# A change to a kernel

A Trainium2 kernel in raw Bass for eight cores. Each change is traced through the code before it is run; then its result is given, and at the end why.

## The inputs

From the reference program:

~~~python
D_MODEL = 1024
BATCH = 32
SEQ = 2048
DEPTH = 1
DEC_BATCH = 32
DEC_SEQ = 16
PAST_LEN = 2048
CHUNK = 64
LRU_WIDTH = D_MODEL // 2
ATTN_WIDTH = D_MODEL - LRU_WIDTH
HEAD_DIM = 64
N_HEADS = ATTN_WIDTH // HEAD_DIM
N_LRU_BLOCKS = 8
LRU_BLOCK = LRU_WIDTH // N_LRU_BLOCKS
CONV_WIDTH = 4
LRU_C = 8.0
LEFT_CHUNKS = 8
BAND = (LEFT_CHUNKS + 1) * CHUNK
MAX_REL = 128
D_FF = ((8 * D_MODEL // 3 + 255) // 256) * 256
IN_COLS = 2 * LRU_WIDTH + 3 * ATTN_WIDTH
EPS = 1e-6
CACHE_ROWS = min(LEFT_CHUNKS * CHUNK, PAST_LEN)
def setup_inputs(seed: int = 0) -> dict:
    key = jax.random.key(seed)
    ks = jax.random.split(key, 24)
    f32 = jnp.float32
    def nrm(k, shape, s):
        return s * jax.random.normal(k, shape, f32)
    u = jax.random.uniform(ks[14], (DEPTH, LRU_WIDTH), f32, 0.9, 0.999)
    s = u ** (1.0 / LRU_C)
    lam = jnp.log(s) - jnp.log1p(-s)
    return {
        'x_prompt': nrm(ks[0], (BATCH, SEQ, D_MODEL), 1.0),
        'x_sample': nrm(ks[1], (DEC_BATCH, DEC_SEQ, D_MODEL), 1.0),
        'state_conv': nrm(ks[2], (DEPTH, DEC_BATCH, CONV_WIDTH - 1, LRU_WIDTH), 1.0),
        'state_lru': nrm(ks[3], (DEPTH, DEC_BATCH, LRU_WIDTH), 0.5),
        'cache_k': nrm(ks[4], (DEPTH, DEC_BATCH, CACHE_ROWS, N_HEADS, HEAD_DIM), 1.0),
        'cache_v': nrm(ks[5], (DEPTH, DEC_BATCH, CACHE_ROWS, N_HEADS, HEAD_DIM), 1.0),
        'norm_mix': 1.0 + nrm(ks[6], (DEPTH, D_MODEL), 0.05),
        'w_in': nrm(ks[7], (DEPTH, D_MODEL, IN_COLS), D_MODEL ** -0.5),
        'conv_w': nrm(ks[8], (DEPTH, CONV_WIDTH, LRU_WIDTH), CONV_WIDTH ** -0.5),
        'conv_b': nrm(ks[9], (DEPTH, LRU_WIDTH), 0.02),
        'lru_wa': nrm(ks[10], (DEPTH, N_LRU_BLOCKS, LRU_BLOCK, LRU_BLOCK), LRU_BLOCK ** -0.5),
        'lru_ba': nrm(ks[11], (DEPTH, LRU_WIDTH), 0.02),
        'lru_wx': nrm(ks[12], (DEPTH, N_LRU_BLOCKS, LRU_BLOCK, LRU_BLOCK), LRU_BLOCK ** -0.5),
        'lru_bx': nrm(ks[13], (DEPTH, LRU_WIDTH), 0.02),
        'lru_lambda': lam,
        'rel_bias': nrm(ks[15], (DEPTH, N_HEADS, 2 * MAX_REL + 1), 0.1),
        'norm_lru_out': 1.0 + nrm(ks[16], (DEPTH, LRU_WIDTH), 0.05),
        'norm_attn_out': 1.0 + nrm(ks[17], (DEPTH, ATTN_WIDTH), 0.05),
        'w_out': nrm(ks[18], (DEPTH, D_MODEL, D_MODEL), D_MODEL ** -0.5),
        'norm_ffn': 1.0 + nrm(ks[19], (DEPTH, D_MODEL), 0.05),
        'w_gate': nrm(ks[20], (DEPTH, D_MODEL, D_FF), D_MODEL ** -0.5),
        'w_up': nrm(ks[21], (DEPTH, D_MODEL, D_FF), D_MODEL ** -0.5),
        'w_down': nrm(ks[22], (DEPTH, D_FF, D_MODEL), D_FF ** -0.5),
        'norm_final': 1.0 + nrm(ks[23], (D_MODEL,), 0.05),
    }
~~~

## The kernel

This version passes the check below. Parts that the changes do not touch are left out, as marked.

~~~python
import numpy as np
from contextlib import ExitStack
import concourse.bass as bass
import concourse.mybir as mybir
from concourse.bass_utils import run_bass_kernel_spmd
F32 = mybir.dt.float32
BF16 = mybir.dt.bfloat16
AF = mybir.ActivationFunctionType
ALU = mybir.AluOpType
D = 1024
LW = 512
DFF = 2816
# ... lines 13 to 16 left out
NCD = dict(allow_slow_non_contiguous=True)
# ... lines 18 to 23 left out
B_GU = list(range(8, 19))
B_DN = list(range(19, 25))
NBLK = 25
NFW = 5
# ... lines 28 to 33 left out
def tiles_of(NSEQ, SEQ, NS, DSEQ):
    NT = SEQ // 512
    tiles = []
# ... lines 37 to 40 left out
    tiles.append(dict(kind="s", s=0, t=0, nb=1, nr=NS * DSEQ, ntok=NS * DSEQ, nseg=NS, L=DSEQ, last=True, row0=0,
                      woff=512, vblk=[4]))
# ... lines 43 to 56 left out
def rounds_of(T, NS):
# ... lines 58 to 61 left out
    for i, (m, hg, kb, fst, lst) in enumerate(us):
        if fst or len(out[-1]) == 3:
            out.append([])
        out[-1].append(i)
    return out + [[]]
def plan_of(T, NS):
    plan = [[] for _ in range(NSLOTS)]
    def put(s, *step):
        plan[s].append(step)
    prompt = T["kind"] == "p"
    for b in range(T["nb"]):
        put(11 + b, "sq1", b)
        put(12 + b, "xs1", b)
        put(14 + b, "t1", b)
    for i, m in enumerate(IN_ORDER[T["kind"]]):
        put(18 + i if prompt else 16 + i + 4 * (i >= 8), "in", m)
    for b in range(T["nb"]):
        put(34 + b if prompt else 24, "v", b)
        if T["last"]:
            put(19 + b if prompt else 24, "k", b)
    if prompt:
        for i in range(len(rounds_of(T, NS))):
            put(34 + i, "att", i)
        for m in range(4):
            put(39 + 4 * m, "sqA", m)
    else:
        for sq in range(NS):
            for half in range(2):
                put(25 + 7 * sq + half, "ckx", sq, half)
                put(26 + 7 * sq + half, "ck", sq, half)
            for i in range(4):
                put((28, 30, 31, 32)[i] + 7 * sq, "att", 4 * sq + i)
            put(29 + 7 * sq, "cv", sq, 0)
            put(30 + 7 * sq, "cv", sq, 1)
        put(54, "att", 4 * NS)
        put(55, "att", 4 * NS + 1)
        put(56, "sqA", 0)
    l = 0 if prompt else 10
    for pr in range(2):
        for q in range(2):
            c = 2 * pr + q
            put(l + (19, 29)[pr] + q, "conv", c)
            put(l + (21, 31)[pr] + q, "ucb", c)
            put(l + (21, 28)[pr] + q, "gelA", c)
            put(l + (23, 30)[pr] + q, "gelB", c)
            put(l + (24, 32)[pr] + q, "ga", c)
            put(l + (26, 34)[pr], "root", c)
# ... lines 109 to 114 stand in the diff
        put(s + 1, "yab", b)
        put(s + 2, "tA", b)
        put(s + 3, "o", b, 0)
        put(s + 4 if prompt else s + 3, "o", b, 1)
        put(s + 5, "sq2", b)
        put(s + 7, "xs2", b)
        put(s + 8, "t2", b)
    return plan
def build(NSEQ, SEQ, NS, DSEQ=16):
# ... lines 124 to 127 left out
    state_conv = dt("state_conv", [NS, 3, LW])
    state_lru = dt("state_lru", [NS, LW])
# ... lines 130 to 149 left out
    O = "ExternalOutput"
    y_prompt = dt("y_prompt", [NSEQ * SEQ, D], O)
    y_sample = dt("y_sample", [NS * DSEQ, D], O)
    prompt_conv = dt("prompt_conv", [NSEQ, 3, LW], O)
    prompt_lru = dt("prompt_lru", [NSEQ, LW], O)
    prompt_k = dt("prompt_k", [NSEQ, 512, 512], O)
    prompt_v = dt("prompt_v", [NSEQ, 512, 512], O)
    sample_conv = dt("sample_conv", [NS, 3, LW], O)
    sample_lru = dt("sample_lru", [NS, LW], O)
# ... lines 159 to 163 left out
    tiles = tiles_of(NSEQ, SEQ, NS, DSEQ)
    J = len(tiles)
    BLK, UN, GRP, KV, LAST = [0], [0], [0], [0], [0]
    for T in tiles:
        BLK.append(BLK[-1] + T["nb"])
        UN.append(UN[-1] + len(units_of(T, NS)))
# ... lines 170 to 175 stand in the diff
    mix = lambda p, s: plans[p][s] if p < J else []
    def chunk(j, s):
        return ("gu"[s % 2], s // 2) if s < 2 * NF else ("d", (s - 2 * NF) // 11, (s - 2 * NF) % 11)
    fturn, mturn, mpos, xturn, fn, mn, mlast = {}, {}, {}, {}, [0] * 4, [0] * 3, 0
# ... lines 180 to 190 left out
    for p in range(J + 2):
        for s in range(NSLOTS):
            now += 1
            if p >= 2 and s < tiles[p - 2]["nb"]:
                xturn["n3", p - 2, s] = len(xturn)
            if p < J and 5 <= s < 5 + tiles[p]["nb"]:
                xload_at[p, s - 5] = now
            if 1 <= p <= J:
                j, ck = p - 1, chunk(p - 1, s)
                if ck[0] in "gu":
                    take_f((ck[0], j, ck[1]), s % 4)
                    if ck[0] == "g":
                        f_loads.append([(j, "gu", ck[1]), ("u", j, ck[1]), now + 1])
                else:
                    if ck[2] == 0:
                        for b in range(tiles[j]["nb"]):
                            take_f(("d", j, ck[1], b), b)
                    if ck[2] % 2 == 0:
                        i = ck[2] // 2
                        f_loads.append([(j, "dn", ck[1], i), 10 * j + 5 * ck[1] + i + 1 if i < 5 else
                                        ("d", j, ck[1], tiles[j]["nb"] - 1), now + (1 if i < 5 else 0)])
            for step in mix(p, s):
                nbank = 3 if tiles[p]["kind"] == "p" else 2
                kind, a = step[0], step[1:]
                if kind in ("t1", "t2", "tA", "in", "v", "k", "ssl", "o", "ck"):
# ... lines 216 to 231 left out
                if kind == "o" and a == (0, 0):
                    for half in range(4):
                        m_loads.append([(p, "out", half), ("o", p, tiles[p]["nb"] - 1, 1)])
# ... lines 235 to 240 left out
    slot0 = xload_at[J - 1, 0] - 5
    order += [(slot0 + 5, -2, 0, ("state",))]
    for sq in range(NS):
        for half in range(2):
            order += [(slot0 + (28 + 7 * (sq - 1) + half if sq else 10), 2, half, ("ck", sq, half)),
                      (slot0 + (31 + 7 * (sq - 1) + half if sq else 10), 3, half, ("cv", sq, half))]
    order = [o[3] for o in sorted(order, key=lambda o: o[:3])]
    with ExitStack() as es:
        sb = lambda n, s, d=F32: es.enter_context(nc.sbuf_tensor(n, s, d))
        sem = lambda n: es.enter_context(nc.semaphore(n))
        fw = sb("fw", [128, NFW, 2048], BF16)
        mw = sb("mw", [128, NMW, 2048], BF16)
        X = sb("X", [128, 2, 4, D])
        actT = sb("actT", [128, 8, 512], BF16)
        ffnT = sb("ffnT", [128, 8, 512], BF16)
        hT = sb("hT", [128, NF, 512], BF16)
        tmp = sb("tmp", [128, 2, 4, 512])
        upre = sb("upre", [128, 4, 515])
        gbuf = sb("gbuf", [128, 4, 512])
        qT = sb("qT", [128, 8, 512], BF16)
        kT = sb("kT", [128, 4, 1024], BF16)
        vext = sb("vext", [128, 8, 8, 66], BF16)
        ucb = sb("ucb", [128, 2, 512], BF16)
        y2 = sb("y2", [128, 2, 512], BF16)
        pT = sb("pT", [128, 4, 512], BF16)
        ya = sb("ya", [128, 4, 512])
        yab = sb("yab", [128, 2, 512], BF16)
        xsb = sb("xsb", [128, 2, D], BF16)
        biasT = sb("biasT", [128, 3, 8, 128], BF16)
        biasN = sb("biasN", [64, 8, 64], BF16)
        scr = sb("scr", [128, 2, 512])
        gfin = sb("gfin", [128, D])
        gw = sb("gw", [128, 2, 4, 128], BF16)
        ident = sb("ident", [128, 128], BF16)
        ones = sb("ones", [128, 2], BF16)
# ... lines 276 to 282 stand in the diff
        psM = [pp("psM%d" % i) for i in range(3)]
        psO = pp("psO")
        CW = lambda j, c: cst[:, j * 4 + c: j * 4 + c + 1]
        CB = lambda c: cst[:, 16 + c: 17 + c]
# ... lines 287 to 294 left out
        with ExitStack() as es1:
# ... lines 296 to 302 left out
            u_misc, u_e0, u_e1, u_e2 = sem("u_misc"), sem("u_e0"), sem("u_e1"), sem("u_e2")
            u_stg, u_wsc = [sem("u_stg0"), sem("u_stg1")], [sem("u_wsc0"), sem("u_wsc1")]
            u_gst, u_mask, u_bn, u_id, u_half, u_lam, u_ext, u_b, u_cvt_act, u_cvt_dve = (
                sem("u_" + n) for n in ("gst", "mask", "bn", "id", "half", "lam", "ext", "b", "cvt_act", "cvt_dve"))
# ... lines 307 to 309 left out
            for blk in range(NBLK):
                n_stg[blk % 2] += 16 * (2 if blk in B_GU else 1)
                stg_at.append(n_stg[blk % 2])
                k = 1 if blk in B_DN else 4 if blk in B_OUT else 8
                parts.append(parts[-1] + k)
                act_at.append(sum(on_act(i) for i in range(parts[-1])))
                dve_at.append(parts[-1] - act_at[-1])
# ... lines 317 to 365 left out
            def _(sp):
                for gi, src in enumerate([norm_mix, norm_ffn]):
                    sp.dma_start(out=gains[:, gi, :], in_=src.rearrange("(k p) -> p k", p=128), **NCD).then_inc(u_misc, 16)
                sp.dma_start(out=gains[:, 2, 0:4], in_=norm_lru_out.rearrange("(k p) -> p k", p=128), **NCD).then_inc(u_misc, 16)
                sp.dma_start(out=gains[:, 2, 4:8], in_=norm_attn_out.rearrange("(k p) -> p k", p=128), **NCD).then_inc(u_misc, 16)
                sp.dma_start(out=cst[:, 0:16].rearrange("p (j c) -> p j c", j=4),
                             in_=conv_w.rearrange("j (c p) -> p j c", p=128), **NCD).then_inc(u_misc, 16)
                for col, src in [(16, conv_b), (20, lru_ba), (24, lru_bx), (36, lru_lambda)]:
                    sp.dma_start(out=cst[:, col:col + 4], in_=src.rearrange("(c p) -> p c", p=128), **NCD).then_inc(u_misc, 16)
                sp.dma_start(out=CBH, in_=bass.AP(tensor=rel_bias.tensor, offset=256, ap=[[0, 128], [257, 8]]),
                             **NCD).then_inc(u_misc, 16)
# ... lines 377 to 380 left out
                for g, src in enumerate([lru_wa, lru_wx]):
                    for n in range(8):
                        jj, hf = n // 2, n % 2
                        sp.dma_start(out=gst[hf * 64:(hf + 1) * 64, g, jj, hf * 64:(hf + 1) * 64],
                                     in_=src[n]).then_inc(u_misc, 16)
# ... lines 386 to 400 left out
                for blk in range(NBLK):
# ... lines 402 to 404 left out
                    for dst, src in sources(blk):
                        sp.dma_start(out=dst, in_=src).then_inc(u_stg[blk % 2], 16)
# ... lines 407 to 410 left out
            def _(g):
                g.memset(gst[:], 0.0).then_inc(u_gst, 1)
                g.memset(cst[:, 40:41], -0.5).then_inc(u_half, 1)
                g.memset(cst[:, 41:42], 0.5).then_inc(u_half, 1)
# ... lines 415 to 417 left out
                                base=0, channel_multiplier=1).then_inc(u_id, 1)
                g.memset(BNf[:], NEG).then_inc(u_bn, 1)
                g.memset(ones[:], 1.0).then_inc(u_half, 1)
                for blk in range(8):
# ... lines 422 to 427 stand in the diff
                g.memset(biasT[0:64, 0, :, 64:128], NEG).then_inc(u_mask, 1)
                g.wait_ge(u_b, 4)
                g.memset(biasT[64:128, 2, :, 0:64], NEG).then_inc(u_mask, 1)
                for blk in range(NBLK):
# ... lines 432 to 479 left out
                            a.activation(out=ov, in_=iv, func=AF.Copy,
                                         scale=1.0 if gain is None else gain).then_inc(u_cvt_act, 1)
        block = es.enter_context(nc.Block())
        s_f = [sem("f%d" % i) for i in range(NFW)]
# ... lines 484 to 492 stand in the diff
        m_filled = [sem("m_filled%d" % i) for i in range(3)]
        m_taken = [sem("m_taken%d" % i) for i in range(3)]
# ... lines 495 to 505 stand in the diff
        bank = lambda key: mturn[key][0]
        fbank = lambda key: fturn[key][0]
        V = lambda T, c, k: tmp[:, c % 2, k - 1, 0:T["ntok"]]
        yv = lambda c: gbuf[:, c, :].bitcast(BF16)[:, 0:512]
        def kvst(T, which, b):
            if which == "k":
                return ya[0:T["nr"], b, :]
            return upre[0:T["nr"], b, 3:515] if T["kind"] == "p" else ya[0:T["nr"], 3, :]
# ... lines 514 to 519 stand in the diff
            e.wait_ge(m_taken[mturn[key][0]], mturn[key][1] + 1)
        def wait_ffilled(e, key):
            e.wait_ge(f_filled[fturn[key][0]], fturn[key][1] + 1)
        def wait_ftaken(e, key):
# ... lines 524 to 533 left out
        def _(pe):
# ... lines 535 to 554 left out
            def feed_forward(j, s):
                T = tiles[j]
                nb, nr, TS, ck = T["nb"], T["nr"], slice(0, T["ntok"]), chunk(j, s)
                if ck[0] in "gu":
                    f = ck[1]
# ... lines 560 to 589 left out
            def project(p, T, m):
                TS = slice(0, T["ntok"])
# ... lines 592 to 612 left out
            def gates(p, T, c):
                TS = slice(0, T["ntok"])
# ... lines 615 to 619 left out
            def squares(p, T, pr):
                nr = T["nr"]
                pe.wait_ge(g_y2, 4 * p + 2 * pr + 2)
# ... lines 623 to 628 left out
            def scores(p, T, u):
                m, hg, kb, _, _ = units[p][u]
# ... lines 631 to 651 left out
            def values(p, T, u):
                m, hg, kb, fst, lst = units[p][u]
                if T["kind"] == "p":
                    nk, w, vb, o = 128, 128, (4 * T["t"] + m - 4 + kb) % 8, psO
                    if fst:
                        wait_taken(pe, ("v", p, m))
                        if GRP[p] + 2 * m + hg:
                            pe.wait_ge(d_fin, GRP[p] + 2 * m + hg)
                else:
                    nk, w, vb, o = 128 if m < NS else 64, 64, kb, (psO, psM[2])[hg]
                    if fst:
                        wait_taken(pe, ("v", p, 0))
                        pe.wait_ge(d_fin, GRP[p])
                        pe.wait_ge(m_taken[2], mn[2])
                    if m < NS:
                        pe.wait_ge(a_cv, 4 * m + kb + 1)
# ... lines 668 to 674 left out
            def attention(p, T, i):
# ... lines 676 to 682 left out
                for u in rounds[p][i]:
                    if T["kind"] == "s" and u % 8 == 0 and u < 8 * NS:
                        for half in range(2):
                            wait_taken(pe, ("ck", p, u // 8, half))
                    scores(p, T, u)
            def y_transposes(p, T, b):
                nr = T["nr"]
                pe.wait_ge(d_yab, BLK[p] + b + 1)
# ... lines 691 to 695 left out
            def out(p, T, b, half):
                nr = T["nr"]
                if b == 0 and half == 0:
                    pe.wait_ge(d_yl, 4 * p + 4)
# ... lines 700 to 711 left out
            for p in range(J + 1):
                for s in range(NSLOTS):
                    if p:
                        feed_forward(p - 1, s)
                    for kind, *a in mix(p, s):
# ... lines 717 to 727 left out
                        elif kind == "ck":
                            transposes(("ck", p, a[0], a[1]), d_ck, 2 * a[0] + a[1] + 1, 128)
# ... lines 730 to 735 left out
                        elif kind == "t2":
                            transposes(("t2", p, a[0]), d_xs2, BLK[p] + a[0] + 1, T["nr"])
        @block.scalar
        def _(a):
            def feed_forward(j, s):
                ck, TS = chunk(j, s), slice(0, tiles[j]["ntok"])
                if ck[0] == "g":
                    f = ck[1]
# ... lines 744 to 748 left out
            def square3(j, b):
                nr, q = tiles[j]["nr"], xturn["n3", j, b] % 2
# ... lines 751 to 753 left out
                a.activation(out=xsb[0:nr, q, :], in_=X[0:nr, j % 2, b, :], func=AF.Square,
                             accum_out=st[0:nr, SS3 + b:SS3 + b + 1]).then_inc(a_sq3, 1)
            def square1(p, T, b):
# ... lines 757 to 759 left out
                a.activation(out=xsb[0:nr, q, :], in_=X[0:nr, p % 2, b, :], func=AF.Square,
                             accum_out=st[0:nr, SS1 + b:SS1 + b + 1]).then_inc(a_sq1, 1)
            def evict(key, dst, n, nr, b):
                if b % 2 == 0:
                    t = bank(key)
                    wait_filled(a, key)
                    a.activation(out=dst[:, :, b * 128:b * 128 + nr], in_=bf8(t)[:, 0:n, 0:nr],
                                 func=AF.Copy).then_inc(m_taken[t], 1)
            def project(p, T, m):
                TS, c, t = slice(0, T["ntok"]), m % 4, bank(("in", p, m))
                wait_filled(a, ("in", p, m))
                if m < 4:
# ... lines 772 to 778 stand in the diff
                elif m < 8:
                    if p:
                        wait_filled(a, ("o", p - 1, tiles[p - 1]["nb"] - 1, 1))
                    a.activation(out=gbuf[:, c, TS], in_=psM[t][:, TS], func=AF.Copy).then_inc(m_taken[t], 1)
# ... lines 783 to 789 left out
            def rows(p, T, which, b):
                nr, t = T["nr"], bank((which, p, b))
                wait_filled(a, (which, p, b))
                if which == "v":
                    i = a.activation(out=vext[0:nr, T["vblk"][b], :, 0:64],
                                     in_=psM[t][0:nr, :].rearrange("p (h d) -> p h d", h=8), func=AF.Copy)
                    if not T["last"]:
                        i.then_inc(m_taken[t], 1)
                if T["last"]:
# ... lines 799 to 806 stand in the diff
                a.wait_ge(d_cv, 16 * p + 4 * c + 4)
                if c >= 2:
                    wait_filled(a, ("ga", p, c - 2, 1))
                a.activation(out=ucb[:, c % 2, TS], in_=V(T, c, 4), func=AF.Copy).then_inc(a_ucb, 1)
            def gelu_square(p, T, c):
                TS = slice(0, T["ntok"])
                wait_taken(a, ("in", p, 4 + c))
                if 4 * p + c - 1 > 0:
                    a.wait_ge(d_b, 4 * p + c - 1)
                a.activation(out=V(T, c, 1), in_=gbuf[:, c, TS], func=AF.Square).then_inc(a_gsq, 1)
            def gelu_tanh(p, T, c):
                a.wait_ge(g_g2, 4 * p + c + 1)
                a.activation(out=V(T, c, 1), in_=V(T, c, 1), func=AF.Tanh).then_inc(a_tg, 1)
            def gates(p, T, c):
                TS = slice(0, T["ntok"])
                tr, ti = bank(("ga", p, c, 0)), bank(("ga", p, c, 1))
                wait_filled(a, ("ga", p, c, 0))
                a.wait_ge(d_gl, 4 * p + c + 1)
# ... lines 825 to 827 left out
                if 4 * p + c - 1 > 0:
                    a.wait_ge(d_scan, 4 * p + c - 1)
# ... lines 830 to 838 left out
            def cached_keys(p, sq, half):
                t = bank(("ck", p, sq, half))
                wait_filled(a, ("ck", p, sq, half))
# ... lines 842 to 851 left out
            def exponentials(p, T, u):
# ... lines 853 to 858 left out
                else:
                    sv = psM[t][:].rearrange("p (j q) -> p j q", j=4)
                    pv = pT[:, U % 4, 0:256].rearrange("p (j q) -> p j q", j=4)
                    if m < NS:
                        a.wait_ge(g_z, u + 1)
# ... lines 864 to 869 left out
            def square_y(p, T, b):
                nr = T["nr"]
                a.wait_ge(d_fin, GRP[p] + 2 * b + 2)
                if BLK[p] + b >= 1:
                    a.wait_ge(a_sqA, BLK[p] + b)
                a.activation(out=yab[0:nr, b % 2, :], in_=ya[0:nr, b, :], func=AF.Square,
                             accum_out=st[0:nr, SSA + b:SSA + b + 1]).then_inc(a_sqA, 1)
            def square2(p, T, b):
# ... lines 878 to 881 left out
                a.activation(out=xsb[0:nr, q, :], in_=X[0:nr, p % 2, b, :], func=AF.Square,
                             accum_out=st[0:nr, SS2 + b:SS2 + b + 1]).then_inc(a_sq2, 1)
# ... lines 884 to 927 left out
        def _(v):
            def feed_forward(j, s):
                T, ck, TS = tiles[j], chunk(j, s), slice(0, tiles[j]["ntok"])
                nb, nr = T["nb"], T["nr"]
                if ck[0] == "u":
                    f = ck[1]
                    tg, tu, s0 = fbank(("g", j, f)), fbank(("u", j, f)), scr[:, f % 2, TS]
                    v.wait_ge(a_tanh, NF * j + f + 1)
                    v.scalar_tensor_tensor(out=s0, in0=s0, scalar=1.0, in1=psF[tg][:, TS], op0=ALU.add,
# ... lines 937 to 939 left out
                    v.scalar_tensor_tensor(out=hT[:, f, TS], in0=s0, scalar=0.5, in1=psF[tu][:, TS], op0=ALU.mult,
                                           op1=ALU.mult).then_inc(f_taken[tu], 1)
                elif ck[0] == "d" and ck[2] == 10:
                    half = ck[1]
# ... lines 944 to 948 left out
            def final(j, b):
                nr = tiles[j]["nr"]
                v.wait_ge(g_r3, BLK[j] + b + 1)
                v.scalar_tensor_tensor(out=X[0:nr, j % 2, b, :], in0=X[0:nr, j % 2, b, :], scalar=st[0:nr, R3 + b:R3 + b + 1],
                                       in1=gfin[0:nr, :], op0=ALU.mult, op1=ALU.mult).then_inc(d_y, 1)
            def scale(key, rcol, ready, at, done, par, nr, b):
                v.wait_ge(ready, at)
                v.tensor_scalar(out=xsb[0:nr, xturn[key] % 2, :], in0=X[0:nr, par, b, :],
                                scalar1=st[0:nr, rcol + b:rcol + b + 1], scalar2=None, op0=ALU.mult).then_inc(done, 1)
            def evict(key, dst, n, nr, b):
                if b % 2:
                    t = bank(key)
                    wait_filled(v, key)
                    v.tensor_copy(out=dst[:, :, b * 128:b * 128 + nr], in_=bf8(t)[:, 0:n, 0:nr]).then_inc(m_taken[t], 1)
            def conv(p, T, c):
                L = T["L"]
# ... lines 965 to 971 stand in the diff
                n = 16 * p + 4 * c
                v.tensor_scalar(out=V4, in0=uv(T, c)[:, :, 3:3 + L], scalar1=CW(3, c), scalar2=CB(c), op0=ALU.mult,
                                op1=ALU.add).then_inc(d_cv, 1)
                for i, k in enumerate((2, 1, 0)):
                    v.wait_ge(d_cv, n + i + 1)
                    v.scalar_tensor_tensor(out=V4, in0=uv(T, c)[:, :, k:k + L], scalar=CW(k, c), in1=V4, op0=ALU.mult,
                                           op1=ALU.add).then_inc(d_cv, 1)
            def gelu(p, T, c):
                TS = slice(0, T["ntok"])
                v.wait_ge(a_tg, 4 * p + c + 1)
                v.scalar_tensor_tensor(out=gbuf[:, c, TS], in0=V(T, c, 1), scalar=1.0, in1=gbuf[:, c, TS], op0=ALU.add,
                                       op1=ALU.mult).then_inc(d_gl, 1)
            def gate(p, T, c):
                wait_taken(v, ("ga", p, c, 1))
                v.wait_ge(d_cv, 16 * p + 4 * c + 4)
                v.scalar_tensor_tensor(out=V(T, c, 2), in0=V(T, c, 2), scalar=1.0, in1=V(T, c, 4), op0=ALU.add,
                                       op1=ALU.mult).then_inc(d_iu, 1)
            def scan(p, T, c):
                TS = slice(0, T["ntok"])
                V1, V2, V3, V4 = (V(T, c, k) for k in (1, 2, 3, 4))
                v.wait_ge(a_sqrt, 4 * p + c + 1)
                v.wait_ge(d_iu, 4 * p + c + 1)
                v.tensor_tensor(out=V2, in0=V2, in1=V1, op=ALU.mult).then_inc(d_b, 1)
                v.wait_ge(d_b, 4 * p + c + 1)
                if p:
                    v.wait_ge(g_hp, 4 * (p - 1) + c + 1)
                for sg in range(T["nseg"]):
                    i = v.tensor_tensor_scan(out=seg(T, V4)[:, sg, :], data0=seg(T, V3)[:, sg, :],
                                             data1=seg(T, V2)[:, sg, :], initial=hprev[:, c, sg:sg + 1], op0=ALU.mult,
                                             op1=ALU.add)
                i.then_inc(d_scan, 1)
# ... lines 1003 to 1008 stand in the diff
                if pr == 0:
                    v.tensor_scalar(out=st[0:nr, SL0:SL0 + nb], in0=psM[t][0:nr, 0:nb], scalar1=1.0 / LW, scalar2=EPS,
                                    op0=ALU.mult, op1=ALU.add).then_inc(m_taken[t], 1)
                else:
                    wait_taken(v, ("ssl", p, 0))
                    v.scalar_tensor_tensor(out=st[0:nr, TLC:TLC + nb], in0=psM[t][0:nr, 0:nb], scalar=1.0 / LW,
                                           in1=st[0:nr, SL0:SL0 + nb], op0=ALU.mult, op1=ALU.add).then_inc(m_taken[t], 1)
            def finish(p, T, u):
                m, hg, kb, _, lst = units[p][u]
# ... lines 1018 to 1022 left out
                r = st[0:nq, RS + hg * 4:RS + hg * 4 + 4]
                v.wait_ge(p_pv, UN[p] + u + 1)
                v.reciprocal(out=r, in_=ov[:, :, 64]).then_inc(d_rc, 1)
                v.wait_ge(d_rc, g + 1)
                if T["last"]:
                    v.wait_ge(s_k, 16 * KV[p + 1])
                v.tensor_tensor(out=ya[0:nq, b, hg * 256:(hg + 1) * 256].rearrange("p (h d) -> p h d", h=4),
                                in0=ov[:, :, 0:64], in1=r.unsqueeze(2).to_broadcast([nq, 4, 64]),
                                op=ALU.mult).then_inc(d_fin, 1)
            def scale_y(p, T, b):
                nr = T["nr"]
                v.wait_ge(g_sca, BLK[p] + b + 1)
                if b >= 2:
                    wait_filled(v, ("tA", p, b - 2))
                v.tensor_scalar(out=yab[0:nr, b % 2, :], in0=ya[0:nr, b, :], scalar1=st[0:nr, SCA + b:SCA + b + 1],
                                scalar2=None, op0=ALU.mult).then_inc(d_yab, 1)
            def residual(p, T, b, half):
# ... lines 1040 to 1042 left out
                v.scalar_tensor_tensor(out=xh, in0=psM[t][0:nr, :], scalar=st[0:nr, RL + b:RL + b + 1], in1=xh,
                                       op0=ALU.mult, op1=ALU.add).then_inc(m_taken[t], 1)
            def cached_keys(p, sq, half):
                q = xturn["ck", p, sq, half] % 2
                v.wait_ge(s_ck[half], 16 * (sq + 1))
                wait_xsb(v, ("ck", p, sq, half))
                v.tensor_copy(out=xsb[:, q, :].rearrange("p (cb f) -> p cb f", cb=2), in_=cstK(half)).then_inc(d_ck, 1)
            for p in range(J + 2):
                for s in range(NSLOTS):
                    if 1 <= p <= J:
                        feed_forward(p - 1, s)
                    if p >= 2 and 1 <= s <= tiles[p - 2]["nb"]:
                        final(p - 2, s - 1)
                    for kind, *x in mix(p, s):
                        T = tiles[p]
                        if kind == "xs1":
                            scale(("t1", p, x[0]), R1, g_r1, BLK[p] + x[0] + 1, d_xs1, p % 2, T["nr"], x[0])
                        elif kind == "t1":
                            evict(("t1", p, x[0]), actT, 8, T["nr"], x[0])
                        elif kind == "conv":
                            conv(p, T, x[0])
                        elif kind == "gelB":
                            gelu(p, T, x[0])
                        elif kind == "ga":
                            gate(p, T, x[0])
                        elif kind == "scan":
# ... lines 1069 to 1074 stand in the diff
                            for u in rounds[p][x[0] - 1]:
                                finish(p, T, u)
                        elif kind == "yab":
                            scale_y(p, T, x[0])
# ... lines 1079 to 1082 left out
                        elif kind == "xs2":
                            scale(("t2", p, x[0]), R2, g_r2, BLK[p] + x[0] + 1, d_xs2, p % 2, T["nr"], x[0])
# ... lines 1085 to 1087 left out
        def _(g):
            def rsqrt(nr, ss, tc, rc, ready, at, mid, done):
                g.wait_ge(ready, at)
                g.tensor_scalar(out=st[0:nr, tc:tc + 1], in0=st[0:nr, ss:ss + 1], scalar1=1.0 / D, scalar2=EPS, op0=ALU.mult,
                                op1=ALU.add).then_inc(mid, 1)
                g.wait_ge(mid, at)
                g.tensor_tensor(out=st[0:nr, rc:rc + 1], in0=st[0:nr, tc:tc + 1], in1=EM05[0:nr, :], op=ALU.pow).then_inc(done, 1)
            def store(j, b):
                T = tiles[j]
                nr, r0 = T["nr"], T["row0"] + b * 128
                g.wait_ge(d_y, BLK[j] + b + 1)
                g.dma_start(out=(y_prompt if T["kind"] == "p" else y_sample)[r0:r0 + nr, :],
                            in_=X[0:nr, j % 2, b, :]).then_inc(s_y[b], 16)
# ... lines 1101 to 1112 stand in the diff
                        g.memset(upre[:, c, 0:3], 0.0).then_inc(g_hist, 1)
                    else:
                        g.tensor_copy(out=upre[:, c, 0:3], in_=upre[:, c, 512:515]).then_inc(g_hist, 1)
            def rows(p, T, which, b):
                if T["last"]:
                    wait_taken(g, (which, p, b))
                    if T["kind"] == "p":
                        dst = (prompt_v if which == "v" else prompt_k)[T["s"]][b * 128:(b + 1) * 128, :]
                    else:
                        dst = (sample_v if which == "v" else sample_k)[:, :]
                    g.dma_start(out=dst, in_=kvst(T, which, b)).then_inc(s_k if which == "k" else s_v, 16)
            def gelu_poly(p, T, c):
                V1 = V(T, c, 1)
                g.wait_ge(a_gsq, 4 * p + c + 1)
                g.tensor_scalar(out=V1, in0=V1, scalar1=C1, scalar2=C0, op0=ALU.mult, op1=ALU.add).then_inc(g_g1, 1)
                g.wait_ge(g_g1, 4 * p + c + 1)
                g.tensor_tensor(out=V1, in0=V1, in1=gbuf[:, c, 0:T["ntok"]], op=ALU.mult).then_inc(g_g2, 1)
            def after_scan(p, T, c):
                TS, nseg, L = slice(0, T["ntok"]), T["nseg"], T["L"]
# ... lines 1132 to 1145 stand in the diff
                g.wait_ge(d_yl, 4 * p + c + 1)
                if c >= 2:
                    wait_filled(g, ("ssl", p, 0))
                elif p:
                    wait_filled(g, ("ssl", p - 1, 1))
                g.tensor_tensor(out=y2[:, c % 2, TS], in0=yv(c)[:, TS], in1=yv(c)[:, TS], op=ALU.mult).then_inc(g_y2, 1)
            def lru_scale(p, T):
                nb, nr = T["nb"], T["nr"]
                wait_taken(g, ("ssl", p, 1))
                g.tensor_tensor(out=st[0:nr, RL:RL + nb], in0=st[0:nr, TLC:TLC + nb],
                                in1=EM05[0:nr, :].to_broadcast([nr, nb]), op=ALU.pow).then_inc(g_rl, 1)
                g.tensor_tensor(out=st[0:nr, SQL:SQL + nb], in0=st[0:nr, TLC:TLC + nb],
                                in1=EP05[0:nr, :].to_broadcast([nr, nb]), op=ALU.pow).then_inc(g_sql, 1)
            def attention_scale(p, T, b):
                nr, n = T["nr"], BLK[p] + b + 1
                g.wait_ge(a_sqA, n)
                g.tensor_scalar(out=st[0:nr, TAC + b:TAC + b + 1], in0=st[0:nr, SSA + b:SSA + b + 1], scalar1=1.0 / LW,
                                scalar2=EPS, op0=ALU.mult, op1=ALU.add).then_inc(g_ta, 1)
                g.wait_ge(g_ta, n)
                g.tensor_tensor(out=st[0:nr, SCA + b:SCA + b + 1], in0=st[0:nr, TAC + b:TAC + b + 1], in1=EM05[0:nr, :],
                                op=ALU.pow).then_inc(g_sa, 1)
                g.wait_ge(g_sa, n)
# ... lines 1168 to 1173 stand in the diff
                g.memset(pT[:, U % 4, 0:256], 0.0).then_inc(g_z, 1)
            for p in range(J + 2):
                for s in range(NSLOTS):
                    if p >= 2 and s < tiles[p - 2]["nb"]:
                        n = BLK[p - 2] + s + 1
                        rsqrt(tiles[p - 2]["nr"], SS3 + s, T3C + s, R3 + s, a_sq3, n, g_t3, g_r3)
                    if p >= 2 and 1 <= s <= tiles[p - 2]["nb"]:
                        store(p - 2, s - 1)
                    for kind, *x in mix(p, s):
                        T = tiles[p]
                        if kind == "sq1":
                            rsqrt(T["nr"], SS1 + x[0], T1C + x[0], R1 + x[0], a_sq1, BLK[p] + x[0] + 1, g_t1, g_r1)
                        elif kind == "conv":
# ... lines 1187 to 1191 left out
                        elif kind == "scan":
                            after_scan(p, T, x[0])
                        elif kind == "rl":
                            lru_scale(p, T)
                        elif kind == "att" and T["kind"] == "s":
# ... lines 1197 to 1211 stand in the diff
        def _(sp):
            for what, *x in order:
                if what == "f":
                    (j, kind, *at), _, _ = f_loads[x[0]]
                    if x[0] >= NFW:
                        last = f_loads[x[0] - NFW][1]
                        if isinstance(last, int):
                            sp.wait_ge(p_dn, last)
                        else:
                            wait_ffilled(sp, last)
                    if kind == "gu":
                        f = at[0]
                        src = wsc[B_GU[f // 2]][:, (f % 2) * 2048:(f % 2 + 1) * 2048]
                    else:
                        half, i = at
                        w = 2048 if i < 5 else 1024
                        src = wsc[B_DN[i]][:, half * w:(half + 1) * w]
                    w = src.shape[1]
                    sp.dma_start(out=fw[:, x[0] % NFW, 0:w], in_=src).then_inc(s_f[x[0] % NFW], 16)
                elif what == "m":
# ... lines 1232 to 1235 left out
                    src = wsc[blk][:, (i % 2) * 2048:(i % 2 + 1) * 2048]
                    sp.dma_start(out=mw[:, x[0] % NMW, :], in_=src).then_inc(s_m[x[0] % NMW], 16)
                elif what == "x":
                    p, b = x
                    T = tiles[p]
                    if p >= 2:
                        sp.wait_ge(s_y[b], 16 * (p - 1))
                    r0 = T["row0"] + b * 128
# ... lines 1244 to 1260 stand in the diff
                        sp.wait_ge(d_ck, 2 * (sq - 1) + half + 1)
                    elif J >= 3:
                        sp.wait_ge(s_y[1 + half], 16 * (J - 2))
                    sp.dma_start(out=cstK(half), in_=cache_k[sq][half * 256:(half + 1) * 256, :].rearrange("(c p) f -> p c f", p=128)
                                 ).then_inc(s_ck[half], 16)
                elif what == "cv":
# ... lines 1267 to 1269 left out
                    elif half == 0 and J >= 3:
                        sp.wait_ge(s_y[3], 16 * (J - 2))
                    elif half == 1:
                        sp.wait_ge(d_yab, BLK[J - 1])
# ... lines 1274 to 1277 left out
def kernel(**inputs):
    NC = 8
    B, SEQ, _ = inputs["x_prompt"].shape
    DB, DSEQ, _ = inputs["x_sample"].shape
    NSEQ = B // NC
    NS = DB // NC
# ... lines 1284 to 1294 left out
    for c in range(NC):
# ... lines 1296 to 1298 left out
        m["state_conv"] = f(inputs["state_conv"][0, c * NS:(c + 1) * NS])
        m["state_lru"] = f(inputs["state_lru"][0, c * NS:(c + 1) * NS])
        m["cache_k"] = f(inputs["cache_k"][0, c * NS:(c + 1) * NS]).reshape(NS, 512, 512)
        m["cache_v"] = f(inputs["cache_v"][0, c * NS:(c + 1) * NS]).reshape(NS, 512, 512)
        in_maps.append(m)
# ... lines 1304 to 1317 left out
~~~

## The check

Each version is built for the chip and then run in the instruction-level simulator with its race detector on. The run must end, and the outputs must be finite and agree with the reference within bounds. A version can fail by a data race, a semaphore race, a deadlock, NaN or inf, wrong values, a read of memory that it has not written, or a refusal by the build. The simulator fills memory that was never written with NaN and refuses most reads of bytes that still belong to an earlier tile.

## Change 1, to the kernel above

~~~diff
--- before.py
+++ after.py
@@ -109,6 +109,9 @@
             put(l + (27, 35)[pr] + q, "scan", c)
         put(l + (31, 39)[pr], "ssl", pr)
     put(l + 39, "rl")
+    put(l + 38, "tail")
+    if not prompt:
+        put(18, "state")
     for b in range(T["nb"]):
         s = 39 + 4 * b if prompt else 56
         put(s, "sca", b)
@@ -170,6 +173,7 @@
         GRP.append(GRP[-1] + (8 if T["kind"] == "p" else 2))
         KV.append(KV[-1] + (T["nb"] if T["last"] else 0))
         LAST.append(LAST[-1] + T["last"])
+    GW = [8 * sum(T["last"] * T["nseg"] for T in tiles[:j]) for j in range(J + 1)]
     units = [units_of(T, NS) for T in tiles]
     rounds = [rounds_of(T, NS) for T in tiles]
     plans = [plan_of(T, NS) for T in tiles]
@@ -276,7 +280,8 @@
         cst = sb("cst", [128, 64])
         st = sb("st", [128, 96])
         hprev = sb("hprev", [128, 4, 4])
-        hlast = sb("hlast", [128, 4, 4])
+        tails = sb("tails", [128, 2, 32])
+        rowsT = sb("rowsT", [128, 2, 32])
         gains = sb("gains", [128, 3, 8])
         pp = lambda n: es.enter_context(nc.psum_tensor(n, [128, 512], F32))
         psF = [pp("psF%d" % i) for i in range(4)]
@@ -422,6 +427,8 @@
                     g.memset(vext[:, blk, :, 64:65], 1.0).then_inc(u_half, 1)
                 g.memset(qT[:], 0.0).then_inc(u_half, 1)
                 g.memset(hprev[:], 0.0).then_inc(u_half, 1)
+                g.memset(tails[:], 0.0).then_inc(u_half, 1)
+                g.memset(rowsT[:], 0.0).then_inc(u_half, 1)
                 g.memset(upre[:], 0.0).then_inc(u_half, 1)
                 g.memset(biasT[:, 0, :, :], 0.0).then_inc(u_mask, 1)
                 g.wait_ge(u_mask, 1)
@@ -484,9 +491,7 @@
         s_m = [sem("m%d" % i) for i in range(NMW)]
         s_x = [sem("x%d" % b) for b in range(4)]
         s_y = [sem("y%d" % b) for b in range(4)]
-        s_conv = [sem("conv%d" % c) for c in range(4)]
-        s_lru = [sem("lru%d" % c) for c in range(4)]
-        s_k, s_v, s_state = sem("k"), sem("v"), sem("state")
+        s_k, s_v, s_state, s_tail = sem("k"), sem("v"), sem("state"), sem("tail")
         s_ck, s_cv = [sem("ck%d" % h) for h in range(2)], [sem("cv%d" % h) for h in range(2)]
         f_filled = [sem("f_filled%d" % i) for i in range(4)]
         f_taken = [sem("f_taken%d" % i) for i in range(4)]
@@ -495,11 +500,11 @@
         p_pv, p_dn = sem("p_pv"), sem("p_dn")
         a_sq1, a_ucb, a_gsq, a_e1, a_e2, a_tg, a_sqrt, a_sqA, a_sq2, a_tanh, a_sq3, a_cv = (
             sem("a_" + n) for n in ("sq1", "ucb", "gsq", "e1", "e2", "tg", "sqrt", "sqA", "sq2", "tanh", "sq3", "cv"))
-        d_xs1, d_cv, d_iu, d_gl, d_b, d_scan, d_yl, d_rc, d_fin, d_ssl, d_yab, d_xs2, d_y, d_ck = (
-            sem("d_" + n) for n in ("xs1", "conv", "iu", "gl", "b", "scan", "yl", "rc", "fin", "ssl", "yab", "xs2", "y", "ck"))
-        g_t1, g_r1, g_hist, g_g1, g_g2, g_hp, g_y2, g_rl, g_sql, g_ta, g_sa, g_sca, g_t2, g_r2, g_t3, g_r3, g_z, g_hl = (
+        d_xs1, d_cv, d_iu, d_gl, d_b, d_scan, d_yl, d_rc, d_fin, d_ssl, d_yab, d_xs2, d_y, d_ck, d_tail, d_st = (
+            sem("d_" + n) for n in ("xs1", "conv", "iu", "gl", "b", "scan", "yl", "rc", "fin", "ssl", "yab", "xs2", "y", "ck", "tail", "st"))
+        g_t1, g_r1, g_hist, g_g1, g_g2, g_hp, g_y2, g_rl, g_sql, g_ta, g_sa, g_sca, g_t2, g_r2, g_t3, g_r3, g_z, g_w, g_si = (
             sem("g_" + n) for n in ("t1", "r1", "hist", "g1", "g2", "hp", "y2", "rl", "sql", "ta", "sa", "sca", "t2",
-                                    "r2", "t3", "r3", "z", "hl"))
+                                    "r2", "t3", "r3", "z", "w", "si"))
         uv = lambda T, c: upre[:, c, 0:T["nseg"] * (3 + T["L"])].rearrange("p (s l) -> p s l", s=T["nseg"])
         seg = lambda T, V: V.rearrange("p (s l) -> p s l", s=T["nseg"])
         bf8 = lambda bank: psM[bank][:].bitcast(BF16).rearrange("p (k c) -> p k c", k=8)
@@ -514,6 +519,18 @@
         xpar = (J - 1) % 2
         cstK = lambda half: X[:, xpar, 1 + half, :].rearrange("p (c f) -> p c f", c=2)
         cstV = lambda half: X[:, xpar, 3, :].rearrange("p (c f) -> p c f", c=2) if half == 0 else ya[:, 1:3, :]
+        CV = lambda sg: 12 * (sg % 2)
+        HV = lambda sg: 24 + 4 * (sg % 2)
+        def tail_views(conv, lru, nseg):
+            out = []
+            for kb in range((nseg + 1) // 2):
+                n = min(2, nseg - 2 * kb)
+                cr = conv[2 * kb:2 * kb + n].rearrange("s j (c p) -> (s j c) p", p=128)
+                hr = lru[2 * kb:2 * kb + n].rearrange("s (c p) -> (s c) p", p=128)
+                for g in range(4):
+                    out.append((cr[:, 32 * g:32 * g + 32], rowsT[32 * g:32 * g + 12 * n, kb, :]))
+                    out.append((hr[:, 32 * g:32 * g + 32], rowsT[32 * g + 24:32 * g + 24 + 4 * n, kb, :]))
+            return out
         def wait_filled(e, key):
             e.wait_ge(m_filled[mturn[key][0]], mturn[key][1] + 1)
         def wait_taken(e, key):
@@ -772,7 +789,6 @@
                     if p:
                         a.wait_ge(g_hist, 4 * (p - 1) + c + 1)
                     if LAST[p]:
-                        a.wait_ge(s_conv[c], 16 * LAST[p])
                         a.wait_ge(s_v, 16 * KV[p])
                     a.activation(out=uv(T, c)[:, :, 3:3 + T["L"]], in_=seg(T, psM[t][:, TS]),
                                  func=AF.Copy).then_inc(m_taken[t], 1)
@@ -799,8 +815,7 @@
                     if which == "k" or T["kind"] == "s":
                         a.wait_ge(d_yab, BLK[p])
                     else:
-                        a.wait_ge(d_cv, 16 * p + 16)
-                        a.wait_ge(s_conv[b], 16 * (LAST[p] + T["nseg"]))
+                        a.wait_ge(g_hist, 4 * p + 4)
                     a.activation(out=kvst(T, which, b), in_=psM[t][0:nr, :], func=AF.Copy).then_inc(m_taken[t], 1)
             def conv_copy(p, T, c):
                 TS = slice(0, T["ntok"])
@@ -965,7 +980,7 @@
                 V4 = seg(T, V(T, c, 4))
                 wait_taken(v, ("in", p, c))
                 if T["kind"] == "s":
-                    v.wait_ge(s_state, 16 * (4 * NS + 4))
+                    v.wait_ge(g_si, 3 * ((NS + 1) // 2))
                 if 4 * p + c - 1 > 0:
                     v.wait_ge(d_yl, 4 * p + c - 1)
                     v.wait_ge(g_hp, 4 * p + c - 1)
@@ -1003,6 +1018,14 @@
                 v.wait_ge(d_scan, 4 * p + c + 1)
                 v.scalar_tensor_tensor(out=yv(c)[:, TS], in0=gbuf[:, c, TS], scalar=0.5, in1=V4, op0=ALU.mult,
                                        op1=ALU.mult).then_inc(d_yl, 1)
+            def tail(p, T):
+                v.wait_ge(g_w, GW[p + 1])
+                if LAST[p]:
+                    v.wait_ge(s_tail, 16 * 8 * LAST[p])
+                v.transpose(out=rowsT[:], in_=tails[:]).then_inc(d_tail, 1)
+            def state():
+                v.wait_ge(s_state, 16 * 8 * ((NS + 1) // 2))
+                v.transpose(out=tails[:], in_=rowsT[:]).then_inc(d_st, 1)
             def sum_squares(p, T, pr):
                 nb, nr, t = T["nb"], T["nr"], bank(("ssl", p, pr))
                 wait_filled(v, ("ssl", p, pr))
@@ -1069,6 +1092,10 @@
                             scan(p, T, x[0])
                         elif kind == "ssl":
                             sum_squares(p, T, x[0])
+                        elif kind == "tail" and T["last"]:
+                            tail(p, T)
+                        elif kind == "state":
+                            state()
                         elif kind == "ckx":
                             cached_keys(p, x[0], x[1])
                         elif kind == "att" and x[0]:
@@ -1101,12 +1128,13 @@
             def history(p, T, c):
                 if T["last"]:
                     wait_taken(g, ("in", p, c))
+                    if c == 0 and LAST[p]:
+                        g.wait_ge(d_tail, LAST[p])
                     if T["kind"] == "s":
-                        g.wait_ge(s_state, 16 * (4 * NS + 4))
+                        g.wait_ge(g_si, 3 * ((NS + 1) // 2))
                     for sg in range(T["nseg"]):
-                        dst = (prompt_conv[T["s"]] if T["kind"] == "p" else sample_conv[sg])[:, c * 128:(c + 1) * 128]
-                        g.dma_start(out=dst.rearrange("j p -> p j"), in_=uv(T, c)[:, sg, T["L"]:T["L"] + 3],
-                                    **NCD).then_inc(s_conv[c], 16)
+                        g.tensor_copy(out=tails[:, sg // 2, CV(sg):CV(sg) + 12].rearrange("p (j c) -> p j c", c=4)[:, :, c],
+                                      in_=uv(T, c)[:, sg, T["L"]:T["L"] + 3]).then_inc(g_w, 1)
                 if T["kind"] == "p":
                     g.wait_ge(d_cv, 16 * p + 4 * c + 4)
                     if T["last"]:
@@ -1132,14 +1160,9 @@
                 V4 = V(T, c, 4)
                 g.wait_ge(d_scan, 4 * p + c + 1)
                 if T["last"]:
-                    if LAST[p]:
-                        g.wait_ge(s_lru[c], 16 * LAST[p])
-                    g.tensor_copy(out=hlast[:, c, 0:nseg], in_=seg(T, V4)[:, :, L - 1]).then_inc(g_hl, 1)
-                    g.wait_ge(g_hl, 4 * LAST[p] + c + 1)
                     for sg in range(nseg):
-                        dst = (prompt_lru[T["s"]] if T["kind"] == "p" else sample_lru[sg])[c * 128:(c + 1) * 128]
-                        g.dma_start(out=dst.rearrange("(p o) -> p o", o=1), in_=hlast[:, c, sg:sg + 1],
-                                    **NCD).then_inc(s_lru[c], 16)
+                        g.tensor_copy(out=tails[:, sg // 2, HV(sg) + c:HV(sg) + c + 1],
+                                      in_=seg(T, V4)[:, sg, L - 1:L]).then_inc(g_w, 1)
                     g.memset(hprev[:, c, 0:1], 0.0).then_inc(g_hp, 1)
                 else:
                     g.tensor_copy(out=hprev[:, c, 0:1], in_=V4[:, T["ntok"] - 1:T["ntok"]]).then_inc(g_hp, 1)
@@ -1168,6 +1191,24 @@
                 g.wait_ge(g_sql, p + 1)
                 g.tensor_tensor(out=st[0:nr, SCA + b:SCA + b + 1], in0=st[0:nr, SCA + b:SCA + b + 1],
                                 in1=st[0:nr, SQL + b:SQL + b + 1], op=ALU.mult).then_inc(g_sca, 1)
+            def tail(p, T):
+                g.wait_ge(d_tail, LAST[p] + 1)
+                conv, lru = (prompt_conv, prompt_lru) if T["kind"] == "p" else (sample_conv, sample_lru)
+                s0 = T["s"] if T["kind"] == "p" else 0
+                for dst, src in tail_views(conv[s0:s0 + T["nseg"]], lru[s0:s0 + T["nseg"]], T["nseg"]):
+                    g.dma_start(out=dst, in_=src).then_inc(s_tail, 16)
+            def state(p):
+                g.wait_ge(d_st, 1)
+                g.wait_ge(g_hist, 4 * p)
+                g.wait_ge(g_hp, 4 * p)
+                g.wait_ge(s_v, 16 * KV[p])
+                for kb in range((NS + 1) // 2):
+                    for s2 in range(2):
+                        sg = 2 * kb + s2
+                        g.tensor_copy(out=upre[:, :, sg * 19:sg * 19 + 3],
+                                      in_=tails[:, kb, CV(sg):CV(sg) + 12].rearrange("p (j c) -> p c j", c=4)).then_inc(g_si, 1)
+                    g.tensor_copy(out=hprev[:, :, 2 * kb:2 * kb + 2],
+                                  in_=tails[:, kb, 24:32].rearrange("p (s c) -> p c s", s=2)).then_inc(g_si, 1)
             def clear(p, u):
                 U = UN[p] + u
                 g.wait_ge(p_pv, U - 3)
@@ -1197,15 +1238,17 @@
                             for u in rounds[p][x[0]]:
                                 if units[p][u][0] < NS:
                                     clear(p, u)
+                        elif kind == "tail" and T["last"]:
+                            tail(p, T)
+                        elif kind == "state":
+                            state(p)
                         elif kind == "sca":
                             attention_scale(p, T, x[0])
                         elif kind == "sq2":
                             rsqrt(T["nr"], SS2 + x[0], T2C + x[0], R2 + x[0], a_sq2, BLK[p] + x[0] + 1, g_t2, g_r2)
-            n_p = LAST[J - 1]
             for b in range(4):
                 g.wait_ge(s_y[b], 16 * (J if b == 0 else J - 1))
-                g.wait_ge(s_conv[b], 16 * (n_p + NS))
-                g.wait_ge(s_lru[b], 16 * (n_p + NS))
+            g.wait_ge(s_tail, 16 * 8 * (LAST[J - 1] + (NS + 1) // 2))
             g.wait_ge(s_k, 16 * KV[J])
             g.wait_ge(s_v, 16 * KV[J])
         @block.sync
@@ -1244,17 +1287,10 @@
                     sp.dma_start(out=X[0:T["nr"], p % 2, b, :], in_=(xp if T["kind"] == "p" else xs)[r0:r0 + T["nr"], :]
                                  ).then_inc(s_x[b], 16)
                 elif what == "state":
-                    sp.wait_ge(s_v, 16 * KV[J - 1])
-                    for c in range(4):
-                        sp.wait_ge(g_hist, 4 * (J - 1))
-                        sp.wait_ge(s_conv[c], 16 * LAST[J - 1])
-                        sp.wait_ge(g_hp, 4 * (J - 1))
-                        for sg in range(NS):
-                            sp.dma_start(out=upre[:, c, sg * 19:sg * 19 + 3],
-                                         in_=state_conv[sg][:, c * 128:(c + 1) * 128].rearrange("j p -> p j"),
-                                         **NCD).then_inc(s_state, 16)
-                        sp.dma_start(out=hprev[:, c, 0:NS], in_=state_lru[:, c * 128:(c + 1) * 128].rearrange("s p -> p s"),
-                                     **NCD).then_inc(s_state, 16)
+                    sp.wait_ge(s_tail, 16 * 8 * LAST[J - 1])
+                    sp.wait_ge(d_tail, LAST[J - 1])
+                    for src, dst in tail_views(state_conv, state_lru, NS):
+                        sp.dma_start(out=dst, in_=src).then_inc(s_state, 16)
                 elif what == "ck":
                     sq, half = x
                     if sq:
~~~

### Trace

1. Hunks in diff order.
   - `plan_of` gains a step "tail" at slot l+38 and, for the sample tile, "state" at slot 18.
   - `GW` is a prefix count over last tiles.
   - `hlast` goes; `tails` and `rowsT` [128,2,32] F32 come, with two `u_half` memsets.
   - `s_conv` and `s_lru` go; `s_tail`, `d_tail`, `d_st`, `g_w`, `g_si` come.
   - `CV`, `HV` and `tail_views` are added.
   - ACT `project` loses its `s_conv` wait. ACT `rows` for "v" now waits on `g_hist`.
   - DVE `conv` waits on `g_si`; DVE gains `tail` and `state`.
   - Pool `history` and `after_scan` copy into `tails`; Pool gains `tail` and `state`.
   - The final waits change, and the SP "state" load now fills `rowsT`.

2. Layout. Does `tail_views` match the columns?
   - `conv[2kb:2kb+n].rearrange("s j (c p) -> (s j c) p", p=128)` has strides 1536, 512, 128, so the row is 12s+4j+c with uniform step 128.
   - Pool writes column `CV(sg)` + 4j + c, where `CV` is 0 or 12. The LRU columns are 24+4s+c on both sides.
   - The Trainium skill (VectorE) states that the DVE transpose works on independent 32×32 blocks. So rowsT[32g+r, kb, q] = tails[32g+q, kb, r], which is channel 128c+32g+q. `cr[:, 32g:32g+32]` names just those channels.
   - For n=2, rows 0..23 and 24..31 fill each quadrant. For a prompt (n=1) they are 0..11 and 24..27. The layout agrees, and the inverse transpose in `state` uses the same map.

3. Operands.
   - `[:, :, c]` of the (j c) view is [128,3], against `uv(...)[:, sg, L:L+3]`, also [128,3]; indices 512..514 (prompt) and 16..18 (sample) end the 3+L row.
   - `upre[:, :, sg*19:sg*19+3]` is [128,4,3], against "p c j", the same shape.
   - `hprev[:, :, 2kb:2kb+2]` is [128,4,2], against "p c s".
   - All are SBUF F32, legal for Pool. The transpose is SBUF to SBUF with both dims multiples of 32. The Trainium skill does not give a dtype limit for it.
   - The DMAs have a contiguous innermost run of 32 floats, so dropping `NCD` costs nothing.

4. Counts, NSEQ=4, SEQ=2048, NS=4: 16 prompt tiles plus the sample, J=17, LAST[16]=4.
   - A prompt last tile adds 4 conv and 4 LRU increments to `g_w`, 8 in all; the sample adds 16+16=32. GW[4]=8, GW[16]=32, GW[17]=64, matching `8*sum(...)`.
   - `s_tail` gains 8·16=128 per prompt last tile and 256 for the sample. The final wait is 128·(4+2)=768, equal to the total.
   - `s_state` receives 16 DMAs, 256; the wait is 16·8·2=256.
   - `g_si` gets 3 per kb, 6; the wait is 3·2=6.

5. Reuse of `tails`. Can Pool overwrite it while DVE transposes?
   - `history` at c=0 waits `d_tail` ≥ LAST[p], so the second last tile waits for 1 and the sample for 4. Later c and the `after_scan` copies follow that wait on Pool.
   - DVE waits `g_w` ≥ GW[p+1] before reading.
   - The state transpose also overwrites `tails`; it waits for `s_state`, whose DMAs follow SP's `d_tail` ≥ 4. Sample copies then wait for `g_si` ≥ 6, which follows the Pool reads of the state. Closed.

6. Reuse of `rowsT`. Prompt 1's transpose waits `s_tail` ≥ 128, prompt 3's ≥ 384.
   - The SP load waits 512 and `d_tail` 4, so all old stores have read.
   - The sample's transpose overwrites it after DVE's own read in `state`: that read completes at `d_st`, Pool waits on it, and `g_w` 64 comes after. Every batch finishes before the next is issued, so no `s_tail` threshold can be met by mixed DMAs.

7. The removed `s_conv` waits. Can ACT overwrite `upre` 512..514 before the tail copy has read them?
   - `project` still waits `g_hist` ≥ 4(p−1)+c+1, and "v" waits `g_hist` ≥ 4p+4.
   - In `history` the tensor_copy precedes the memset that raises `g_hist`. The Trainium skill calls GpSimd strict FIFO per Q7, with an instruction done only when all eight cores are, so the memset's increment follows the copy's read on every core.
   - The dropped `d_cv` 16p+16 is implied, since `history` waits `d_cv` 16p+4c+4 before each increment.

8. `after_scan` loses `g_hl`. V4 is read by the copies, then the `hprev` memset raises `g_hp`. DVE `conv` reuses V4 after `g_hp` ≥ 4p+c−1. The same FIFO argument covers the copies.

9. State into `upre` and `hprev`. Pool waits `g_hist` 64, `g_hp` 64 and `s_v` 16·KV[16], so the previous tile's conv reads, scans and v stores are over.
   - ACT's sample writes start at column 3 of each 19-wide segment, so they do not overlap the state bytes.
   - DVE `conv` waits `g_si` 6 before reading `upre`, and its scans come later on DVE, so `hprev` is covered too.

10. Deadlock. For a prompt, conv is at slots up to 30 and scan up to 36, so the DVE tail at 38 waits on Pool steps before 38, and the Pool tail waits on DVE's slot 38.
    - "v" at 34 waits for Pool conv steps at or before 30.
    - SP's state entry sits at slot 5 of p=16 and waits for stores issued at slot 38 of p=15. Entries behind it serve later steps.
    - DVE and Pool `state` at 18 need only that load; sample conv at 29 needs `g_si`. No cycle appears. The sample's tail at 48 follows its scans at 37, 38, 45, 46.

11. Initial bytes. Unused columns and `kb`=1 are read by the prompt transposes; the memsets zero both buffers. The two memsets shift the `u_half` counts for `upre`. Any waits on `u_half` are in lines left out, so nothing is concluded from them.

12. Space: +512 bytes, −64, so 448 bytes per partition. `NMW` is in lines left out, so the total cannot be formed; the growth is small.

13. Forecast. The riskiest access is ACT's write of v rows into `upre` against the Pool tail copy. The line closing it is `a.wait_ge(g_hist, 4 * p + 4)`, with the copy ahead of the incrementing memset on Pool. Layout, counts and buffer reuse also close. The remaining doubts are builder limits on the fp32 transpose and any unseen `u_half` waits. A pass is expected.

Verdict before the run: it passes the check (chance of passing: 84 in 100).

### Result

The version passed the check. It also gave the right result on a Trainium2 chip.

## Why change 1 passed

A near version failed with a data race:

~~~text
RaceCondition: Single-core race (core 0)
WRITE(upre) without proper synchronization with prior op WRITE(upre) which is Pool instruction #1131, but this WRITE is only synchronized with Pool instructions through #1130.
Prior Instruction I-37868 :  PL Memset out=[dt.float32@upre_set:[[2060, 128], [515, 4], [1, 76]]] mode=Const constant=0  update:S[g_si]++1
Current Instruction I-29876 : ACT Activation out=[dt.float32@upre_set+3:[[2060, 128], [19, 4], [1, 16]]] in=[dt.float32@psM0_set:[[512, 128], [1, 64]], 0, 1, 0] func=ActivationFunctionType.Copy  update:S[m_taken0]++1
~~~

From that version to this one:

~~~diff
--- before.py
+++ after.py
@@ -981,5 +981,5 @@
                 wait_taken(v, ("in", p, c))
                 if T["kind"] == "s":
-                    v.wait_ge(g_si, 3 * ((NS + 1) // 2) + 1)
+                    v.wait_ge(g_si, 3 * ((NS + 1) // 2))
                 if 4 * p + c - 1 > 0:
                     v.wait_ge(d_yl, 4 * p + c - 1)
@@ -1132,5 +1132,5 @@
                         g.wait_ge(d_tail, LAST[p])
                     if T["kind"] == "s":
-                        g.wait_ge(g_si, 3 * ((NS + 1) // 2) + 1)
+                        g.wait_ge(g_si, 3 * ((NS + 1) // 2))
                     for sg in range(T["nseg"]):
                         g.tensor_copy(out=tails[:, sg // 2, CV(sg):CV(sg) + 12].rearrange("p (j c) -> p j c", c=4)[:, :, c],
@@ -1203,6 +1203,4 @@
                 g.wait_ge(g_hp, 4 * p)
                 g.wait_ge(s_v, 16 * KV[p])
-                g.memset(upre[:, :, 0:NS * 19], 0.0).then_inc(g_si, 1)
-                g.wait_ge(g_si, 1)
                 for kb in range((NS + 1) // 2):
                     for s2 in range(2):
~~~

The place most likely to break is `upre` in the sample tile. Pool's `state` writes the conv history into columns sg*19 to sg*19+2 at slot 18, while ACT's `project` writes columns from 3 on of each 19-wide segment. ACT waits for `g_hist` of the previous tile and for `s_v`, but never for `g_si`, and nothing orders its first write there (c=0) after Pool's copies.

What keeps it right is that the bytes are disjoint: `out=upre[:, :, sg * 19:sg * 19 + 3]` against `out=uv(T, c)[:, :, 3:3 + T["L"]]`. The readers of both parts, DVE `conv` and Pool `history`, wait on `g_si` and on the taken input bank.

The near version shows this. It adds `g.memset(upre[:, :, 0:NS * 19], 0.0).then_inc(g_si, 1)`, which covers 76 columns of each c, including the 16 that ACT writes per segment. The message names that Memset, [1, 76], and the ACT Activation at upre+3, [19, 4], [1, 16], which is synchronized with Pool only through #1130, one short of #1131. The deciding rule, from the message, is that two engines' writes to the same bytes need a wait between them. Without the memset, the 3-column copies share no byte with ACT.

The trace in hindsight. The forecast was right. Step 9 decided it: it gave the disjoint columns that separate the passing version from the near one. The slots in step 10 recount correctly: with l=0 the prompt's conv steps are at 19, 20, 29 and 30, its scans at 27, 28, 35 and 36, and its tail at 38. Its clause that DVE and Pool `state` "need only that load" is too narrow: Pool's `state` also waits for `d_st`, `g_hist`, `g_hp` and `s_v`, as step 9 partly lists. All of these are raised by work that precedes it, so no cycle follows. The other steps hold. Step 11 left any `u_half` waits open. The result settles the fp32 transpose and the build's space for the checker, and the chip run was right as well.

To carry over. When a load into part of an SBUF buffer moves to another engine, compare its exact columns with those a third engine writes unordered; disjoint bytes written by two compute engines need no wait, while a wider clear does.
